# A change to a kernel

A Trainium2 kernel in raw Bass. Each change is traced through the code before it is run; then its result is given, and at the end why.

## The inputs

From the reference program:

~~~python
D_MODEL = 1024
BATCH = 1
SEQ = 512
DEPTH = 1
ATTN_HEADS = 8
HEAD_DIM = 64
ATTN_WIDTH = ATTN_HEADS * HEAD_DIM
MOBA_BLOCK = 256
MOBA_TOPK = 3
MOBA_QCHUNK = 128
REL_BUCKETS = 32
REL_MAX_DISTANCE = 2048
GMLP_WIDTH = D_MODEL // 2
GMLP_GROUPS = 8
GMLP_GROUP_DIM = GMLP_WIDTH // GMLP_GROUPS
GMLP_CHUNK = 128
PEER_HEADS = 8
PEER_NKEYS = 128
PEER_EXPERTS = PEER_NKEYS * PEER_NKEYS
PEER_QDIM = 128
PEER_HALF = PEER_QDIM // 2
PEER_TOPK = 16
PEER_TOKCHUNK = 128
IN_WIDTH = 3 * ATTN_WIDTH + 2 * GMLP_WIDTH + 2 * D_MODEL
NORM_EPS = 1e-6
NEG_INF = -1e30
kernel_name = "hybrid_moba_gmlp_peer_block"
_drawn_inputs = setup_inputs
def setup_inputs(seed: int = 0) -> dict:
    key = jax.random.key(seed)
    ks = jax.random.split(key, 24)
    f32 = jnp.float32
    L = DEPTH
    def nrm(k, shape, scale):
        return jax.random.normal(k, shape, f32) * scale
    return {
        "x": nrm(ks[0], (BATCH, SEQ, D_MODEL), 1.0),
        "c": nrm(ks[1], (BATCH, D_MODEL), 1.0),
        "ada_w": nrm(ks[2], (L, D_MODEL, 6 * D_MODEL), 0.5 * D_MODEL ** -0.5),
        "ada_b": nrm(ks[3], (L, 6 * D_MODEL), 0.02),
        "pre_g1": 1.0 + nrm(ks[4], (L, D_MODEL), 0.02),
        "post_g1": 1.0 + nrm(ks[5], (L, D_MODEL), 0.02),
        "w_in": nrm(ks[6], (L, D_MODEL, IN_WIDTH), D_MODEL ** -0.5),
        "gmlp_ln_g": 1.0 + nrm(ks[7], (L, GMLP_WIDTH), 0.02),
        "gmlp_ln_b": nrm(ks[8], (L, GMLP_WIDTH), 0.02),
        "gmlp_w_s": nrm(ks[9], (L, GMLP_GROUPS, GMLP_CHUNK, GMLP_CHUNK), GMLP_CHUNK ** -0.5),
        "gmlp_b_s": 1.0 + nrm(ks[10], (L, GMLP_GROUPS, GMLP_CHUNK), 0.02),
        "rel_bias": nrm(ks[11], (REL_BUCKETS, ATTN_HEADS), 0.5),
        "w_branch_attn": nrm(ks[12], (L, ATTN_WIDTH, D_MODEL), ATTN_WIDTH ** -0.5),
        "w_branch_gmlp": nrm(ks[13], (L, GMLP_WIDTH, D_MODEL), GMLP_WIDTH ** -0.5),
        "w_out": nrm(ks[14], (L, D_MODEL, D_MODEL), D_MODEL ** -0.5),
        "pre_g2": 1.0 + nrm(ks[15], (L, D_MODEL), 0.02),
        "post_g2": 1.0 + nrm(ks[16], (L, D_MODEL), 0.02),
        "peer_w_query": nrm(ks[17], (L, D_MODEL, PEER_HEADS * PEER_QDIM), D_MODEL ** -0.5),
        "peer_sub_keys": nrm(ks[18], (L, 2, PEER_NKEYS, PEER_HALF), PEER_HALF ** -0.5),
        "peer_u": nrm(ks[19], (L, PEER_EXPERTS, D_MODEL), D_MODEL ** -0.5),
        "peer_v": nrm(ks[20], (L, PEER_EXPERTS, D_MODEL), D_MODEL ** -0.5),
    }
def setup_inputs(seed=0):
    import zlib
    import numpy as np
    out = dict(_drawn_inputs(seed))
    spreads = {}
    factors = {'gmlp_ln_g': 3.466, 'gmlp_ln_b': 3.648, 'gmlp_b_s': 2.87, 'post_g2': 8.0}
    for name, (base, spread) in spreads.items():
        noise = np.random.default_rng([zlib.crc32(name.encode()), seed]).standard_normal(out[name].shape)
        drawn = base * np.exp(spread * noise) if base else spread * noise
        out[name] = jnp.asarray(drawn.astype(out[name].dtype))
    for name, factor in factors.items():
        out[name] = (out[name] * factor).astype(out[name].dtype)
    return out
~~~

## The kernel

This version passes the check below. Parts that the changes do not touch are left out, as marked.

~~~python
from contextlib import ExitStack
import math
import numpy as np
import concourse.bass as bass
from concourse import mybir
P = 128
D = 1024
S = 512
NT = S // P
KD = D // P
HALF = 512
H, DH = 8, 64
AW = H * DH
GW = D // 2
G, GD = 8, 64
BUCKETS, MAX_DIST = 32, 2048
PH, NK, QD = 8, 128, 128
# ... lines 18 to 31 left out
BLOCKS = [("in", b) for b in IN_ORDER] + [(kind, b) for kind in ("branch", "out") for b in range(2)]
# ... lines 33 to 43 left out
def jobs_of(p):
    (kind, b), q = PAIRS[p]
    if kind == "in":
# ... lines 47 to 55 left out
ROWS = GRP + XGRP
DT = NT - 1
EX = P // 2
# ... lines 59 to 64 stand in the diff
OWN, SPLIT = NT - 1, NT - 2
POOL_ROWS = 2
def bucket_onehot():
# ... lines 68 to 76 left out
    at = 4 + 2 * h if h < 4 else 8 + h
# ... lines 78 to 84 left out
def place(jobs, some):
    for n, job in enumerate(jobs):
        JOBS.setdefault(job, len(JOBS))
        b = some[n % len(some)]
        PLACES[job] = (b, _used[b])
        _used[b] += 1
# ... lines 91 to 96 left out
for _p in range(2, 20):
    place(begun([_p]), (LOW, HIGH)[_p // 4 % 2])
    if ada_behind(_p) is not None:
        place([("ada", ada_behind(_p))], (((HIGH, LOW)[_p // 4 % 2])[3 if _p % 4 == 3 else 2],))
place(begun(fillers(0, 2)), HIGH)
place([("mix", q) for q in range(4)] + [("s", 0, i) for i in range(NT)], LOW)
place([("gT", t) for t in range(NT)], LOW)
_n = 0
for _h in range(H):
    place([("s", _h + 1, i) for i in range(NT) if _h + 1 < H], [(_n + i) % 4 for i in range(4)])
    _n += NT if _h + 1 < H else 0
    place(begun(pairs_before(_h)), HIGH)
    place([("pT", _h, i) for i in range(NT)], [(_n + i) % 4 for i in range(4)])
    _n += NT
    place(begun(pairs_behind(_h)), HIGH)
    place([("pv", _h)], [_n % 4])
    _n += 1
place(begun(range(36, 38)), HIGH)
place(begun(range(38, 40)), LOW)
place(begun(range(40, 42)), HIGH)
place(begun(range(42, 44)), LOW)
_rest = [("mT", t, f) for t in range(NT) for f in range(2)] + [("y", t, f) for t in range(2) for f in range(2)] \
    + [("h2T", 0, f) for f in range(2)] + [("pq", 0, f) for f in range(2)] + [("sc", 0, q) for q in range(4)] \
    + [("y", 2, f) for f in range(2)] \
    + [("h2T", 1, f) for f in range(2)] + [("pq", 1, f) for f in range(2)] + [("sc", 1, q) for q in range(4)] \
    + [("y", 3, f) for f in range(2)] \
    + [("kT", 0)] + [("h2T", 2, f) for f in range(2)] + [("pq", 2, f) for f in range(2)] + [("h2T", 3, f) for f in range(2)]
# ... lines 124 to 130 stand in the diff
def build(nc, x, c, ada_w, ada_b, rows_g, w_in, ln_gb, w_s, b_s, rel, w_branch, w_out, w_query, keys,
  u_exp, u_by_key, v_exp, hot, ident_in, anti_in, out):
    bias_dram = nc.dram_tensor("bias_scratch", [H, 2 * S], F32, kind="Internal").ap()
    ctx = ExitStack()
    with ctx:
        def sb(name, shape, dt=F32):
            return ctx.enter_context(nc.sbuf_tensor(name, shape, dt))
        def sem(name):
            return ctx.enter_context(nc.semaphore(name))
        base_byte = -(-nc.sbuf_base // 64) * 64
        def at(name, kb, shape, dt=F32):
            t = nc.alloc_sbuf_tensor_at(name, shape, dt, offset=base_byte + int(kb * 1024))
            return t[tuple(slice(None) for _ in shape)]
# ... lines 144 to 187 left out
        h2T = at("h2T", 119.5, [P, KD, S])
# ... lines 189 to 215 left out
        h2_hi = at("h2_hi", split_at, [P, KD, DS], F32R)
        h2_lo = at("h2_lo", split_at + 10, [P, KD, DS], F32R)
        picksT = at("picksT", 178.5, [P, 3, DS])
        h2x = at("h2x", 203.5, [P, D])
        idx_by = at("idx_by", 182.25, [P, NK // GRP, ROWS], U32)
        ex_picks = at("ex_picks", 183, [P, 2, EX])
        gate_by = at("gate_by", 175.5, [P, NK // GRP, ROWS])
# ... lines 223 to 229 left out
        staged = [at("staged0", 35.5, [P, NK, P]), at("staged1", 99.5, [P, NK, P]), at("staged2", 67.5, [P, NK, EX])]
        u_raw = at("u_raw", 35.5, [P, STEP, KD, P])
        v_raw = at("v_raw", 51.5, [P, STEP, D])
        w_row = at("w_row", 131.5, [P, STEP, DS])
        u_hi = at("u_hi", 137.5, [P, 2, KD, P], F32R)
        u_lo = at("u_lo", 145.5, [P, 2, KD, P], F32R)
        v_hi = at("v_hi", 153.5, [P, 2, D], F32R)
        v_lo = at("v_lo", 161.5, [P, 2, D], F32R)
        gel = at("gel", 169.5, [P, 2, DS])
        gated = at("gated", 172.5, [P, 2, DS])
        g_both = at("g_both", 177, [P, 2, DS, 2], F32R)
# ... lines 241 to 246 stand in the diff
        y_parts = at("y_parts", 111.5, [P, D])
        junk3 = at("junk3", 115.5, [P, D])
# ... lines 249 to 252 left out
        def y_bank(t, f):
            return (banks[2 * t + f] if t < DT - 1 else banks[6 + f])[:, :]
# ... lines 255 to 268 left out
        ccol, ecol, scol = cols(164, KD), cols(172, KD), cols(180, KD)
# ... lines 270 to 275 left out
        banks = [ctx.enter_context(nc.psum_tensor(f"bank{i}", [P, HALF], F32)) for i in range(8)]
        bank_full = [sem(f"bank_full{i}") for i in range(8)]
        bank_free = [sem(f"bank_free{i}") for i in range(8)]
# ... lines 279 to 295 left out
        x_in = [sem(f"x_in{t}") for t in range(NT)]
        c_in, col_in, gains_in, ident_landed, ln_in, ws_in, bs_in = (
            sem(n) for n in ("c_in", "col_in", "gains_in", "ident_landed", "ln_in", "ws_in", "bs_in"))
        ada_b2_in = sem("ada_b2_in")
        ada_in = [[sem(f"ada_in{r}_{half}") for half in range(2)] for r in range(3)]
        hot_in, rel_in, rel_mask, bias_out, bias_in, keys_in = (
            sem(n) for n in ("hot_in", "rel_in", "rel_mask", "bias_out", "bias_in", "keys_in"))
        blk_in = [[sem(f"blk_in{r}_{half}") for half in range(2)] for r in range(RING)]
        w_hi_done, w_lo_done, pairs_used, h_scaled, h_hi_done, h_lo_done, xn_ready = (
            sem(n) for n in ("w_hi_done", "w_lo_done", "pairs_used", "h_scaled", "h_hi_done", "h_lo_done", "xn_ready"))
        ya_copied, ya_hi_done, ya_lo_done, yg_copied, yg_hi_done, yg_lo_done = (
            sem(n) for n in ("ya_copied", "ya_hi_done", "ya_lo_done", "yg_copied", "yg_hi_done", "yg_lo_done"))
        cond_exp, cond_ready, sq_ready, rstd_ready, pool_const, pool_chain, dve_chain = (
            sem(n) for n in ("cond_exp", "cond_ready", "sq_ready", "rstd_ready", "pool_const", "pool_chain",
                             "dve_chain"))
        v_var, v_rs, v_normed, ws_masked, yg_ready, max_ready, exp_ready, p_ready = (
            sem(n) for n in ("v_var", "v_rs", "v_normed", "ws_masked", "yg_ready", "max_ready",
                             "exp_ready", "p_ready"))
        merged, x_new, h2_ready, idx_ready = (sem(n) for n in ("merged", "x_new", "h2_ready", "idx_ready"))
        wq_in, expd_ready, h2_hi_done, h2_lo_done, picks_ready, hot1_act, hot2_pool, hots_dve, apart_done = (
            sem(n) for n in ("wq_in", "expd_ready", "h2_hi_done", "h2_lo_done", "picks_ready", "hot1_act",
                             "hot2_pool", "hots_dve", "apart_done"))
        w_full, w_staged, picks_copied = sem("w_full"), sem("w_staged"), sem("picks_copied")
        picked, merge_read, own_gelu_done = (
            sem(n) for n in ("picked", "merge_read", "own_gelu_done"))
        w_stored = [sem(f"w_stored{i}") for i in range(2)]
        x_saved, x_returned = sem("x_saved"), sem("x_returned")
        u_raw_in, v_raw_in, w_row_in = ([sem(f"{n}{q}") for q in range(STEP)]
                                        for n in ("u_raw_in", "v_raw_in", "w_row_in"))
        u_hi_done, u_lo_done, v_hi_done, v_lo_done, a_full, gel_done, gated_done, g_hi_done, g_lo_done, v_done = (
            sem(n) for n in ("u_hi_done", "u_lo_done", "v_hi_done", "v_lo_done", "a_full", "gel_done",
                             "gated_done", "g_hi_done", "g_lo_done", "v_done"))
        y_full, y_squared, y_normed = sem("y_full"), sem("y_squared"), sem("y_normed")
        h2x_in, ex_ready, ex_in, ex_placed = (sem(n) for n in ("h2x_in", "ex_ready", "ex_in", "ex_placed"))
        fold_ready, parts_copied, folded = sem("fold_ready"), sem("parts_copied"), sem("folded")
        idx_u_set, idx_v_set, u_rows_in, v_rows_in, u_rows_used, v_rows_used = (
# ... lines 332 to 337 stand in the diff
        w_dram = nc.dram_tensor("w_scratch", [P, NK, DS - EX], F32, kind="Internal").ap()
        x_dram = nc.dram_tensor("x_scratch", [S, D], F32, kind="Internal").ap()
# ... lines 340 to 347 stand in the diff
            def __getitem__(self, b):
                at_b = slice(b, b + 1) if isinstance(b, int) else bass.ds(b, 1)
# ... lines 350 to 356 stand in the diff
                multiplied(eng, jobs[-1])
            else:
# ... lines 359 to 372 left out
        def w_src(kind, b):
            return sources[kind][:, b * HALF:(b + 1) * HALF].rearrange("(k p) n -> p k n", p=P)
        block = ctx.enter_context(nc.Block())
        @block.sync
        def _(sp):
# ... lines 378 to 400 left out
            for t in range(NT):
                sp.dma_start(xr[:, t, :], x[0, t * P:(t + 1) * P, :]).then_inc(x_in[t], 16)
# ... lines 403 to 430 left out
            for t in range(NT):
                sp.dma_start(xr[:, t, :], x[0, t * P:(t + 1) * P, :]).then_inc(x_in[t], 16)
            multiplied(sp, *group("ba"), *group("bg"))
# ... lines 434 to 442 stand in the diff
                sp.wait_ge(w_staged, DS_GROUPS * t + hi // 4)
                sp.dma_start(w_dram[:, :, t * P + lo:t * P + hi], staged[t][:, :, lo:hi]).then_inc(signal, 16)
# ... lines 445 to 451 stand in the diff
            sp.wait_ge(picks_ready, SPLIT + 1)
            sp.wait_ge(ex_ready, 1)
            for half in range(2):
                rows, cut = slice(half * EX, (half + 1) * EX), slice(half * EX, (half + 1) * EX)
                sp.dma_start(ex_picks[rows, 0], starts[EX:P, cut]).then_inc(ex_in, 16)
                sp.dma_start(ex_picks[rows, 1], picks[SPLIT][EX:P, 2, cut]).then_inc(ex_in, 16)
# ... lines 458 to 480 stand in the diff
            sp.dma_start(out[0, OWN * P:(OWN + 1) * P, :], acc0).then_inc(out_stored, 16)
            for t in range(DT):
# ... lines 483 to 488 left out
        def _(pool):
# ... lines 490 to 527 left out
            def gather(n, part, table, rows, ix, ix_set, landed):
                slots = slice(part * PART, (part + 1) * PART)
                at_n = slice(n, n + 1) if isinstance(n, int) else bass.ds(n, 1)
                pool.tensor_copy(ix[:, slots], idx_by[:, at_n, slots].rearrange("p o s -> p (o s)")).then_inc(ix_set[part], 1)
                pool.wait_ge(ix_set[part], n + 1)
                pool.nop().then_inc(pool_passed, 1)
                for s in range(part * PART, (part + 1) * PART):
                    pool.indirect_dma_start(out=rows[s], out_offset=None, in_=table,
                                            in_offset=bass.IndirectOffsetOnAxis(ap=ix[:, s:s + 1], axis=0))\
                        .then_inc(landed[part], 16)
# ... lines 538 to 541 left out
            def gate_rows(n, g, to, token, some):
# ... lines 543 to 556 left out
                for j in some:
# ... lines 558 to 562 left out
            pool.wait_ge(h2_ready, NT)
# ... lines 564 to 566 left out
            with pool.Fori(EARLY // 4, ALL_GROUPS // 4) as m:
# ... lines 568 to 570 left out
            multiplied(pool, *group("h2T"))
            pool.wait_ge(idx_ready, 1)
            pool.wait_ge(w_stored[1], 32)
# ... lines 574 to 579 stand in the diff
                for part in range(2):
                    pool.wait_ge(u_rows_used[part], n + 1)
                    pool.nop().then_inc(pool_passed, 1)
                    gather_u(n + 1, part)
                for part in range(2):
                    pool.wait_ge(v_rows_used[part], n + 1)
                    pool.nop().then_inc(pool_passed, 1)
                    gather_v(n + 1, part)
            with pool.Fori(0, N_STEP - 1) as n:
# ... lines 589 to 599 left out
        def _(pe):
# ... lines 601 to 604 left out
            def full(last, *job):
                last.then_inc(bank_full[PLACES[job][0]], 1)
            def product(job, pairs):
                o = start(*job)
                for k, (a, b) in enumerate(pairs):
                    last = pe.matmul(o[:, :], a, b, start=(k == 0), stop=(k == len(pairs) - 1))
                full(last, *job)
            def transposes(job, blocks):
                o = start(*job)
                for k, a in enumerate(blocks):
                    last = pe.transpose(o[:, k * P:(k + 1) * P], a, ident[:, :])
# ... lines 616 to 630 left out
            def columns(b):
# ... lines 632 to 635 left out
                for j in range(4):
                    last = pe.matmul(o[:, j:j + 1], sums[:, n % 2, j * P:(j + 1) * P], ones[:, 0:1], start=True, stop=True)
                full(last, "col", b)
            def pair(p, some=range(4)):
                block, q = PAIRS[p]
                jobs, first, last_pair = jobs_of(p)
# ... lines 642 to 652 left out
                for j, job in enumerate(jobs):
# ... lines 654 to 657 left out
                    for c in range(2):
# ... lines 659 to 663 left out
                        for n, (a, b) in enumerate(terms):
                            last = pe.matmul(o[:, :], a, b, start=(first and c == 0 and n == 0),
# ... lines 666 to 668 left out
                if not last_pair and 3 in some:
                    last.then_inc(pairs_used, 1)
# ... lines 671 to 699 left out
            for q in range(4):
                o = start("mix", q)
                for e in range(2):
                    g = 2 * q + e
                    last = pe.matmul(o[:, e * 256:(e + 1) * 256], wsT[:, g, :], zv[:, :, g * GD:(g + 1) * GD],
# ... lines 705 to 713 left out
            for h in range(H):
# ... lines 715 to 729 left out
                for j in range(NT):
                    last = pe.matmul(o[r0:r0 + DH, j * P:S], va[:, j, h * DH:(h + 1) * DH],
# ... lines 732 to 750 left out
            def h2_across(t):
                pe.wait_ge(h2_ready, t + 1)
                for f in range(2):
                    transposes(("h2T", t, f), [h2[t][:, (4 * f + k) * P:(4 * f + k + 1) * P] for k in range(4)])
            def query(t, n):
                f, j = n // 4, n % 4
                o = start("pq", t, f) if j == 0 else bank("pq", t, f)
                for k in range(KD):
                    last = pe.matmul(o[:, j * P:(j + 1) * P], wq[:, f, k, j * P:(j + 1) * P],
# ... lines 760 to 762 left out
            def match_keys(t, some=range(4)):
                for f in sorted({q // 2 for q in some}):
                    stored(pe, ("pq", t, f))
                for q in some:
                    o = start("sc", t, q)
                    for e in range(2):
                        last = pe.matmul(o[:, e * 256:(e + 1) * 256], pqT[:, 2 * q + e, :], skb,
# ... lines 770 to 774 left out
            def across(t):
                h2_across(t)
                stored(pe, ("h2T", t, 0), ("h2T", t, 1))
# ... lines 778 to 795 left out
            stored(pe, *[j for j in JOBS if j not in BESIDE and JOBS[j] >= JOBS["h2T", 3, 1] - 7])
            def spread(g, place, ones, gates):
# ... lines 798 to 801 left out
                    pe.wait_ge(w_staged, g - 1)
                for j in range(4):
# ... lines 804 to 809 stand in the diff
                spread(g, g, first_hot1[g % 2], first_hot2[g % 2])
                if g < len(WITH_GROUP):
                    step, t, n = WITH_GROUP[g]
                    if step == "query":
# ... lines 814 to 819 stand in the diff
            stored(pe, ("kT", 1), ("kT", 2))
            with pe.Fori(EARLY // 4, ALL_GROUPS // 4) as m:
                for q in range(4):
                    pe.wait_ge(hots_dve, m * 4 + (q - (EARLY - 1)))
# ... lines 824 to 831 stand in the diff
                for k in range(KD):
                    pe.matmul(o, u_hi[:, r, k], h2_hi[:, k], start=(k == 0), stop=False)
# ... lines 834 to 840 stand in the diff
                both = g_both[:, r, DS - EX:DS].rearrange("p t a -> p (t a)")
                for f in range(2):
                    o, half = banks[2 * (DT - 1) + f][:, :], slice(f * HALF, (f + 1) * HALF)
                    pe.matmul(o, both, v_hi[:, r, half], start=is_first, stop=False)
                    last = pe.matmul(o, both, v_lo[:, r, half], start=False, stop=is_last)
                if is_last:
                    last.then_inc(y_full, 1)
                for t in range(DT - 1):
                    hi, lo = (g_both[:, r, t * P:(t + 1) * P, a] for a in range(2))
                    for f in range(2):
                        o, half = banks[2 * t + f][:, :], slice(f * HALF, (f + 1) * HALF)
                        pe.matmul(o, hi, v_hi[:, r, half], start=is_first, stop=False)
                        pe.matmul(o, hi, v_lo[:, r, half], start=False, stop=False)
                        last = pe.matmul(o, lo, v_hi[:, r, half], start=False, stop=is_last)
                    if is_last:
                        last.then_inc(y_full, 1)
                if not is_last:
                    last.then_inc(v_done, 1)
# ... lines 859 to 875 stand in the diff
            for f in range(2):
                half = slice(f * HALF, (f + 1) * HALF)
                pe.matmul(banks[6 + f][EX:P, :], fold[:, 1], acc_x[:, half], start=True, stop=True)
                pe.wait_ge(parts_copied, f + 1)
                pe.matmul(banks[6 + f][0:EX, :], fold[:, 0], y_parts[:, half], start=True, stop=True).then_inc(folded, 1)
        @block.scalar
        def _(act):
# ... lines 883 to 892 left out
            for t in range(NT):
                act.wait_ge(x_in[t], 16)
                squares(0, t, xr[:, t, :], junk)
            for f in range(2):
                o = take(act, "ext", f)
                act.activation(ext[:, f * HALF:(f + 1) * HALF], o[0:H, :], ACT.Copy).then_inc(free("ext", f), 1)
            for t in range(NT):
                act.wait_ge(rstd_ready, t + 1)
                act.activation(nat[:, t, :], xr[:, t, :], ACT.Copy, scale=rstd(0, t)).then_inc(xn_ready, 1)
            for t in range(NT):
                for f in range(2):
                    o = take(act, "xT", t, f)
                    act.activation(quads(xnT, t, f), four(o), ACT.Copy).then_inc(free("xT", t, f), 1)
            def high(p):
# ... lines 907 to 910 left out
                act.activation(w_hi[hi_slot(p)], ring[:, SLOT[block], 2 * q:2 * q + 2], ACT.Copy).then_inc(w_hi_done, 1)
            def rows_high(q):
                act.wait_ge(h_scaled, q + 1)
                act.activation(hT_hi[:, 2 * q:2 * q + 2], xnT[:, 2 * q:2 * q + 2], ACT.Copy).then_inc(h_hi_done, 1)
            def bias_rows(heads):
                for h in heads:
                    o = take(act, "bt", h)
                    act.activation(bias[:, h, :], o[:, :], ACT.Copy).then_inc(free("bt", h), 1)
            def out_of_banks(b):
                for j in range(4):
                    o = take(act, "in", b, j)
                    done = free("in", b, j)
                    if b == 0:
                        act.activation(qT[:, j, :], o[:, :], ACT.Copy, scale=DH ** -0.5).then_inc(done, 1)
                    elif b < 3:
                        act.activation((kT, va)[b - 1][:, j, :], o[:, :], ACT.Copy).then_inc(done, 1)
                    else:
                        act.activation((zu, zv)[b - 3][:, j, :], o[:, :], ACT.Gelu_apprx_tanh).then_inc(done, 1)
# ... lines 929 to 965 left out
            for h in range(H):
# ... lines 967 to 983 left out
                act.activation(ya_raw[r0:r0 + DH, h // 2, :], o[r0:r0 + DH, :], ACT.Copy).then_inc(free("pv", h), 1)
                if h < 4:
                    high(27 + 2 * h)
                if h % 2 == 1:
                    stored(act, ("pv", h - 1), ("pv", h))
                    act.activation(ya_hi[:, h // 2], ya_raw[:, h // 2], ACT.Copy).then_inc(ya_hi_done, 1)
                if h in (0, 2):
                    half = slice(h, h + 2)
                    stored(act, *group("gT"))
                    act.activation(yg_hi[:, half], yg_raw[:, half], ACT.Copy).then_inc(yg_hi_done, 1)
            for p in range(38, 44):
                high(p)
            for t in range(NT):
                for f in range(2):
# ... lines 998 to 1000 left out
                    act.activation(quads(mT, t, f), four(o), ACT.Copy, scale=0.5).then_inc(free("mT", t, f), 1)
# ... lines 1002 to 1025 left out
            def h2_across(t):
                for f in range(2):
                    o = take(act, "h2T", t, f)
                    act.activation(quads(h2T, t, f), four(o), ACT.Copy).then_inc(free("h2T", t, f), 1)
            def query(t, f):
# ... lines 1031 to 1033 left out
                act.activation(pqT[:, 4 * f:4 * f + 4, :], four(o), ACT.Copy).then_inc(free("pq", t, f), 1)
            def match_keys(t, some=range(4)):
# ... lines 1036 to 1039 left out
                for q in some:
                    o = take(act, "sc", t, q)
                    act.activation(scores[:, t % 2, 2 * q:2 * q + 2, :], o[:, :].rearrange("p (e k) -> p e k", e=2),
                                   ACT.Copy).then_inc(free("sc", t, q), 1)
# ... lines 1044 to 1068 left out
            def stage(g, r, t, at_token):
# ... lines 1070 to 1072 left out
                act.activation(staged[t][:, :, tokens], o, ACT.Copy).then_inc(w_staged, 1)
            def stages(t, lo, hi):
                with act.Fori(lo, hi) as m:
# ... lines 1076 to 1089 left out
            act.wait_ge(h2_ready, NT)
# ... lines 1091 to 1094 left out
            first_hots(0)
            first_hots(1)
            query(2, 1)
# ... lines 1098 to 1103 stand in the diff
                if step == "query" and n in (3, 7):
                    query(t, n // 4)
                elif step == "match":
# ... lines 1107 to 1112 left out
            act.activation(h2_hi, h2T[:, :, 0:DS], ACT.Copy).then_inc(h2_hi_done, 1)
# ... lines 1114 to 1118 left out
            act.wait_ge(ex_in, 64)
            multiplied(act, ("kT", 1), *group("pq"))
# ... lines 1121 to 1156 stand in the diff
            act.wait_ge(w_stored[1], 32)
            act.wait_ge(w_staged, ALL_GROUPS)
            u_high(0, 0)
# ... lines 1160 to 1178 stand in the diff
            act.wait_ge(y_full, 1)
            for f in range(2):
                act.activation(y_parts[:, f * HALF:(f + 1) * HALF], banks[2 * (DT - 1) + f][:, :], ACT.Copy)\
# ... lines 1182 to 1192 left out
        def _(dve):
# ... lines 1194 to 1206 left out
            dve.tensor_copy(gain1_col, o[:, 2 * KD:3 * KD]).then_inc(free("colT"), 1)
# ... lines 1208 to 1380 left out
            def x_step(t):
                dve.wait_ge(rstd_ready, NORM_NO[1, t])
                dve.wait_ge(x_in[t], 32)
                link(dve.scalar_tensor_tensor(nat[:, t, :], nat[:, t, :], rstd(1, t), mod(2), ALU.mult, ALU.mult))
                dve.tensor_tensor(xr[:, t, :], xr[:, t, :], nat[:, t, :], ALU.add).then_inc(x_new, 1)
            def h2_step(t):
# ... lines 1387 to 1389 left out
                dve.tensor_tensor(rows, rows, mod(3), ALU.add).then_inc(h2_ready, 1)
# ... lines 1391 to 1396 left out
            def pick(t):
                side = [scores[:, t % 2, n // 2, (n % 2) * NK:(n % 2 + 1) * NK] for n in range(2 * PH)]
                place, top_f = places_of(t)
# ... lines 1400 to 1463 left out
                first = starts.rearrange("p (h k) -> p h k", h=PH)
# ... lines 1465 to 1510 left out
            dve.wait_ge(h2_ready, 2)
# ... lines 1512 to 1525 left out
            dve.tensor_tensor(h2_lo, h2T[:, :, 0:DS], h2_hi.bitcast(F32), ALU.subtract).then_inc(h2_lo_done, 1)
            by_four = [picks[OWN][:, a].rearrange("p (n s) -> p n s", s=GRP) for a in range(3)]
            mine = (slice(0, 3, 2), slice(0, 2)), (slice(4, 6), slice(2, 4))
            for to, of in mine:
                ins = dve.scalar_tensor_tensor(idx_by[:, :, to], by_four[0][:, :, of], float(NK), by_four[1][:, :, of],
# ... lines 1531 to 1538 left out
            with dve.Fori(EARLY // 4, ALL_GROUPS // 4) as m:
                for r in range(4):
# ... lines 1541 to 1544 left out
                    for j in range(4 if r % 2 == 0 else 4 - POOL_ROWS):
                        token = bass.ds(m * 16 + (4 * r + j), 1)
                        ins = dve.tensor_scalar(hot2[r][:, j], lane, picksT[:, 1, token], picksT[:, 2, token],
# ... lines 1548 to 1582 stand in the diff
                rows_in = 16 * PART
                if q < 2:
                    dve.wait_ge(u_rows_in[part], n * rows_in + rows_in)
                    for s in slots:
                        ins = dve.scalar_tensor_tensor(u_rows[s], u_rows[s], 1.0, h2x if s in EXTRA else h2_own,
                                                       ALU.mult, ALU.mult, accum_out=dots[:, s:s + 1])
                    ins.then_inc(u_rows_used[part], 1)
                    return
                after_first = not isinstance(n, int) or n > 0
                if q == 2:
                    dve.wait_ge(own_gelu_done, n + 1)
                    if after_first:
                        dve.wait_ge(v_rows_used[1], n)
                    at_n = slice(n, n + 1) if isinstance(n, int) else bass.ds(n, 1)
                    dve.tensor_tensor(coef, dots_gelu, gate_by[:, at_n].rearrange("p o s -> p (o s)"), ALU.mult)\
                        .then_inc(coef_tick, 1)
                    dve.wait_ge(coef_tick, n + 1)
                dve.wait_ge(v_rows_in[part], n * rows_in + rows_in)
                for s in slots:
                    into = acc_x if s in EXTRA else acc0
                    if s == 1 and after_first:
                        dve.wait_ge(acc_tick, n * 4 - 1)
                    elif s == 1:
                        dve.wait_ge(ex_placed, 3)
                    elif s == 2:
                        dve.wait_ge(acc_tick, n * 4 + 1)
                    elif s == 3:
                        dve.wait_ge(acc_tick, n * 4 + 2)
                    elif s == 4:
                        dve.wait_ge(v_rows_used[0], n + 1)
                    elif s == 5:
                        dve.wait_ge(acc_tick, n * 4 + 4)
                    ins = dve.scalar_tensor_tensor(into, v_rows[s], coef[:, s:s + 1], into, ALU.mult, ALU.add)
                    ins.then_inc(v_rows_used[part] if s % PART == PART - 1 else acc_tick, 1)
            u_low(0, 0)
            u_low(1, 1)
            v_low(0, 0)
            dve.wait_ge(h2x_in, 32)
# ... lines 1621 to 1642 stand in the diff
            r = y_rstd[:, DT:DT + 1]
            link(dve.scalar_tensor_tensor(acc0, acc0, r, gate2, ALU.mult, ALU.mult))
            dve.tensor_tensor(acc0, x_back[:, OWN, :], acc0, ALU.add).then_inc(out_ready, 1)
# ... lines 1646 to 1654 left out
def kernel(x, c, ada_w, ada_b, pre_g1, post_g1, w_in, gmlp_ln_g, gmlp_ln_b, gmlp_w_s, gmlp_b_s, rel_bias,
# ... lines 1656 to 1660 left out
    keys = np.zeros((QD, 2 * NK), np.float32)
    for side in range(2):
        keys[side * half:(side + 1) * half, side * NK:(side + 1) * NK] = a(peer_sub_keys)[0, side].T
    arrays = {
        "x": a(x), "c": a(c)[0].reshape(KD, P).T, "ada_w": a(ada_w)[0], "ada_b": a(ada_b)[0],
# ... lines 1666 to 1681 left out
~~~

## The check

Each version is built for the chip and then run in the instruction-level simulator with its race detector on. The run must end, and the outputs must be finite and agree with the reference within bounds. A version can fail by a data race, a semaphore race, a deadlock, NaN or inf, wrong values, a read of memory that it has not written, or a refusal by the build. The simulator fills memory that was never written with NaN and refuses most reads of bytes that still belong to an earlier tile.

## Change 1, to the kernel above

~~~diff
--- before.py
+++ after.py
@@ -59,6 +59,19 @@
 DS = DT * P - EX
 STEP = 4
 N_STEP = NK // STEP
+RUN, AHEAD_AT = 16, 9
+N_RUN = NK // RUN
+def is_ahead(c):
+    return c % RUN == AHEAD_AT
+def computed(n, c):
+    runs, rest = divmod(c, RUN)
+    return n * (RUN - 1) + (runs * (RUN - 1) + rest - (rest > AHEAD_AT))
+def turn(n, c):
+    return n * (RUN // STEP) + (c // STEP + 1)
+def u_turn(n, c):
+    runs, rest = divmod(c, RUN)
+    fewer = int(rest % STEP == AHEAD_AT % STEP)
+    return n * (RUN // STEP - fewer) + (runs * (RUN // STEP - fewer) + rest // STEP + 1 - fewer * (rest > AHEAD_AT))
 CORNER = 4
 CANDS = CORNER * TOPK + (TOPK - CORNER) * CORNER
 EARLY = 28
@@ -124,7 +137,12 @@
 place(_rest, HIGH + LOW)
 BESIDE = [("sc", 2, q) for q in range(4)] + [("pq", 3, f) for f in range(2)] \
     + [("sc", 3, q) for q in range(4)] + [("kT", t) for t in range(1, DT)]
-place(BESIDE, range(6))
+place(BESIDE, range(4))
+AHEAD = [(k, part) for k in range(N_RUN) for part in range(4)]
+AHEAD_WITH = {}
+for _g in range(4, 28):
+    AHEAD_WITH[_g] = [AHEAD.pop(0) for _ in range(min(len(AHEAD), 1 if _g < 10 else 2))]
+AHEAD_OUT = {_g + 1: k for _g in AHEAD_WITH for k, part in AHEAD_WITH[_g] if part == 3}
 WITH_GROUP = [("match", 2, 0)] + [("query", 3, n) for n in range(PH)] + [("match", 3, 0)]
 NORMS = [(0, t) for t in range(NT)] + [(k, t) for t in range(NT) for k in (1, 2)]
 NORM_NO = {norm: n + 1 for n, norm in enumerate(NORMS)}
@@ -241,6 +259,9 @@
         u_rows = [at(f"u_rows{s}", 99.5 + 4 * s, [P, D]) for s in range(ROWS)]
         v_rows = [at(f"v_rows{s}", kb, [P, D]) for s, kb in enumerate((0, 4, 8, 12, 123.5, 127.5))]
         x_back = at("x_back", 35.5, [P, NT, D])
+        u_early = [at(f"u_early{s}", 4 * s, [P, KD, P]) for s in range(4)]
+        a_out = [at(f"a_out{s}", 28 + 1.25 * s, [P, DS]) for s in range(3)]
+        a_early = at("a_early", 32.5, [P, DS])
         acc_x = at("acc_x", 24, [P, D])
         fold = at("fold", 32, [P, 2, EX])
         y_out = at("y_out", 99.5, [P, DT, D])
@@ -332,6 +353,8 @@
             [sem(f"{n}{part}") for part in range(ROWS // PART)]
             for n in ("idx_u_set", "idx_v_set", "u_rows_in", "v_rows_in", "u_rows_used", "v_rows_used"))
         coef_tick, acc_tick = sem("coef_tick"), sem("acc_tick")
+        a_early_full, a_copied, a_saved, a_early_in = (
+            sem(n) for n in ("a_early_full", "a_copied", "a_saved", "a_early_in"))
         chunks_summed, mods_ready = sem("chunks_summed"), sem("mods_ready")
         out_ready, out_stored = sem("out_ready"), sem("out_stored")
         dve_tick, pool_passed, scores_read = sem("dve_tick"), sem("pool_passed"), sem("scores_read")
@@ -340,8 +363,6 @@
         DS_GROUPS = P // 4
         ALL_GROUPS = DS // 4
         v_rows_by = v_exp.rearrange("(i b) d -> b i d", b=NK)
-        def turn(j, q):
-            return j // STEP + 1
         class Blocks:
             def __init__(self, array, axis):
                 self.array, self.axis = array, axis
@@ -350,7 +371,10 @@
                 if self.axis == 0:
                     return self.array[at_b].rearrange("o p n -> (o p) n")
                 return self.array[:, at_b].rearrange("p o n -> p (o n)")
-        u_blocks, v_blocks, w_rows = Blocks(u_by_key, 0), Blocks(v_rows_by, 0), Blocks(w_dram, 1)
+        a_dram = nc.dram_tensor("a_scratch", [N_RUN, P, DS], F32, kind="Internal").ap()
+        u_blocks, v_blocks, w_rows, a_blocks = Blocks(u_by_key, 0), Blocks(v_rows_by, 0), Blocks(w_dram, 1), Blocks(a_dram, 0)
+        def early_landed(k):
+            return x_in[k % 4], 32 + 16 * (k // 4 + 1)
         def pair_done(eng, p):
             jobs, _, last = jobs_of(p)
             if last:
@@ -434,9 +458,20 @@
             for b in range(2):
                 sp.dma_start(wq[:, b], w_query[:, b * HALF:(b + 1) * HALF].rearrange("(k p) n -> p k n", p=P))\
                     .then_inc(wq_in, 16)
-            def load_experts(q, b):
+            def load_units(q, b):
                 sp.dma_start(u_raw[:, q].rearrange("p k e -> p (k e)"), u_blocks[b]).then_inc(u_raw_in[q], 16)
+            def load_values(q, b):
                 sp.dma_start(v_raw[:, q], v_blocks[b]).then_inc(v_raw_in[q], 16)
+            def load_ahead(k):
+                if k >= 4:
+                    sp.wait_ge(a_early_full, k - 3)
+                sp.dma_start(u_early[k % 4].rearrange("p k e -> p (k e)"), u_blocks[RUN * k + AHEAD_AT])\
+                    .then_inc(early_landed(k)[0], 16)
+            def save_ahead(k):
+                sp.wait_ge(a_copied, k + 1)
+                if k:
+                    sp.wait_ge(a_saved, 16 * k)
+                sp.dma_start(a_dram[k], a_out[k % 3]).then_inc(a_saved, 16)
             def load_gates(q, b):
                 sp.dma_start(w_row[:, q, 0:DS - EX], w_rows[b]).then_inc(w_row_in[q], 16)
             def store_gates(t, lo, hi, signal):
@@ -445,7 +480,16 @@
             sp.wait_ge(x_new, NT)
             for t in range(NT):
                 sp.dma_start(x_dram[t * P:(t + 1) * P, :], xr[:, t, :]).then_inc(x_saved, 16)
+            sp.wait_ge(x_saved, 16 * NT)
+            sp.wait_ge(h2_ready, NT)
+            for k in range(4):
+                load_ahead(k)
+            for k in range(4):
+                load_ahead(4 + k)
+                save_ahead(k)
             store_gates(0, 0, EX, w_stored[0])
+            for k in range(4, N_RUN):
+                save_ahead(k)
             sp.wait_ge(scores_read, NT)
             for half in range(2):
                 sp.dma_start(h2x[half * EX:(half + 1) * EX], h2[SPLIT][EX:P]).then_inc(h2x_in, 16)
@@ -458,23 +502,30 @@
             store_gates(0, EX, P, w_stored[0])
             sp.wait_ge(w_stored[0], 32)
             for q in range(STEP):
-                load_experts(q, q)
+                load_units(q, q)
+                load_values(q, q)
             store_gates(1, 0, EX, w_stored[1])
             store_gates(1, EX, P, w_stored[1])
             sp.wait_ge(w_stored[1], 32)
             for q in range(STEP):
                 load_gates(q, q)
-            def refill(n, q):
-                b = n * STEP + q
-                sp.wait_ge(u_lo_done, b + 1)
+            def refill(n, c):
+                b, q = n * RUN + c, c % STEP
                 sp.wait_ge(v_lo_done, b + 1)
                 sp.wait_ge(gated_done, b + 1)
-                load_experts(q, b + STEP)
+                if is_ahead(c + STEP):
+                    sp.dma_start(a_early, a_blocks[n + (c + STEP) // RUN]).then_inc(a_early_in, 16)
+                else:
+                    load_units(q, b + STEP)
+                load_values(q, b + STEP)
                 load_gates(q, b + STEP)
-            with sp.Fori(0, N_STEP - 1) as n:
-                for q in range(STEP):
-                    refill(n, q)
-            sp.wait_ge(u_lo_done, NK)
+            sp.wait_ge(a_saved, 16 * N_RUN)
+            with sp.Fori(0, N_RUN - 1) as n:
+                for place in range(RUN):
+                    refill(n, place)
+            for place in range(RUN - STEP):
+                refill(N_RUN - 1, place)
+            sp.wait_ge(u_lo_done, computed(N_RUN, 0))
             for t in range(NT):
                 sp.dma_start(x_back[:, t, :], x_dram[t * P:(t + 1) * P, :]).then_inc(x_returned, 16)
             sp.wait_ge(out_ready, 1)
@@ -574,6 +625,7 @@
             for part in range(2):
                 gather_u(0, part)
             pool.wait_ge(x_saved, 16 * NT)
+            pool.wait_ge(a_early_full, N_RUN)
             for part in range(2):
                 gather_v(0, part)
             def next_rows(n):
@@ -804,6 +856,16 @@
                     last = pe.matmul(banks[6 + place % 2][:, j * P:(j + 1) * P], ones[:, j], gates[:, j],
                                      start=True, stop=True)
                 last.then_inc(w_full, 1)
+            def first_ahead(k, part):
+                o = banks[4 + k % 2][:, 0:DS]
+                if part == 0:
+                    pe.wait_ge(*early_landed(k))
+                    if k >= 2:
+                        pe.wait_ge(a_copied, k - 1)
+                for d in (2 * part, 2 * part + 1):
+                    last = pe.matmul(o, u_early[k % 4][:, d], h2T[:, d, 0:DS], start=(d == 0), stop=(d == KD - 1))
+                if part == 3:
+                    last.then_inc(a_early_full, 1)
             for g in range(EARLY):
                 pe.wait_ge(hot1_act, g + 1)
                 pe.wait_ge(hot2_pool, g + 1)
@@ -814,6 +876,8 @@
                         query(t, n)
                     else:
                         match_keys(t)
+                for k, part in AHEAD_WITH.get(g, []):
+                    first_ahead(k, part)
             pe.wait_ge(w_staged, EARLY)
             picks_across(1)
             picks_across(2)
@@ -824,8 +888,11 @@
                     if q % 2 == 1:
                         pe.wait_ge(hot2_pool, m * 2 + (EARLY // 2 + q // 2 + 1))
                     spread(m * 4 + q, q, hot1[q], hot2[q])
-            def first(j, r):
-                pe.wait_ge(u_lo_done, j + 1)
+            def first(n, c):
+                if is_ahead(c):
+                    return
+                j, r = n * RUN + c, c % 2
+                pe.wait_ge(u_lo_done, computed(n, c + 1))
                 if not isinstance(j, int) or j >= 2:
                     pe.wait_ge(gel_done, j - 1)
                 o = banks[6 + r][:, 0:DS]
@@ -834,7 +901,8 @@
                     pe.matmul(o, u_hi[:, r, k], h2_lo[:, k], start=False, stop=False)
                     last = pe.matmul(o, u_lo[:, r, k], h2_hi[:, k], start=False, stop=(k == KD - 1))
                 last.then_inc(a_full, 1)
-            def second(j, r):
+            def second(n, c):
+                j, r = n * RUN + c, c % 2
                 pe.wait_ge(v_lo_done, j + 1)
                 pe.wait_ge(g_lo_done, j + 1)
                 is_first, is_last = (isinstance(j, int) and j == n for n in (0, NK - 1))
@@ -859,17 +927,17 @@
             pe.wait_ge(w_staged, ALL_GROUPS)
             pe.wait_ge(h2_lo_done, 1)
             first(0, 0)
-            for q in range(STEP):
-                first(q + 1, (q + 1) % 2)
-                second(q, q % 2)
-            with pe.Fori(1, N_STEP - 1) as n:
-                for q in range(STEP):
-                    first(n * STEP + (q + 1), (q + 1) % 2)
-                    second(n * STEP + q, q % 2)
-            for b in range(NK - STEP, NK):
-                if b + 1 < NK:
-                    first(b + 1, (b + 1) % 2)
-                second(b, b % 2)
+            for c in range(RUN):
+                first(0, c + 1)
+                second(0, c)
+            with pe.Fori(1, N_RUN - 1) as n:
+                for c in range(RUN):
+                    first(n, c + 1)
+                    second(n, c)
+            for c in range(RUN):
+                if c + 1 < RUN:
+                    first(N_RUN - 1, c + 1)
+                second(N_RUN - 1, c)
             pe.wait_ge(fold_ready, 1)
             pe.wait_ge(gel_done, NK)
             pe.wait_ge(v_rows_used[1], N_STEP)
@@ -1098,6 +1166,12 @@
             h2_across(3)
             for g in range(EARLY):
                 stage(g, g % 2, 0, 4 * g)
+                if g in AHEAD_OUT:
+                    k = AHEAD_OUT[g]
+                    act.wait_ge(a_early_full, k + 1)
+                    if k >= 3:
+                        act.wait_ge(a_saved, 16 * (k - 2))
+                    act.activation(a_out[k % 3], banks[4 + k % 2][:, 0:DS], ACT.Copy).then_inc(a_copied, 1)
                 if g + 2 < EARLY:
                     first_hots(g + 2)
                 step, t, n = WITH_GROUP[g] if g < len(WITH_GROUP) else (None, 0, 0)
@@ -1121,36 +1195,43 @@
             stages(1, 0, DS_GROUPS // 2)
             act.wait_ge(w_stored[0], 32)
             stages(2, 0, (ALL_GROUPS - 2 * DS_GROUPS) // 2)
-            def u_high(j, q):
-                r = q % 2
-                act.wait_ge(u_raw_in[q], 16 * turn(j, q))
+            def u_high(n, c):
+                if is_ahead(c):
+                    return
+                j, q, r = n * RUN + c, c % STEP, c % 2
+                act.wait_ge(u_raw_in[q], 16 * u_turn(n, c))
                 if not isinstance(j, int) or j >= 2:
-                    act.wait_ge(a_full, j - 1)
+                    act.wait_ge(a_full, computed(n, c - 1))
                 act.activation(u_hi[:, r], u_raw[:, q], ACT.Copy).then_inc(u_hi_done, 1)
-            def v_high(j, q):
-                r = q % 2
-                act.wait_ge(v_raw_in[q], 16 * turn(j, q))
+            def v_high(n, c):
+                j, q, r = n * RUN + c, c % STEP, c % 2
+                act.wait_ge(v_raw_in[q], 16 * turn(n, c))
                 if not isinstance(j, int) or j >= 2:
                     act.wait_ge(v_done, j - 1)
                 act.activation(v_hi[:, r], v_raw[:, q], ACT.Copy).then_inc(v_hi_done, 1)
-            def half_gates(j, q):
+            def half_gates(n, c):
+                j, q = n * RUN + c, c % STEP
                 at_j = slice(j, j + 1) if isinstance(j, int) else bass.ds(j, 1)
                 act.activation(w_row[:, q, DS - EX:DS], staged[SPLIT][:, at_j].rearrange("p o t -> p (o t)"), ACT.Copy)
-            def block_step(b, q):
-                r = q % 2
-                act.wait_ge(a_full, b + 1)
+            def block_step(n, c):
+                b, r = n * RUN + c, c % 2
+                if is_ahead(c):
+                    act.wait_ge(a_early_in, n * 16 + 16)
+                else:
+                    act.wait_ge(a_full, computed(n, c + 1))
                 if not isinstance(b, int) or b >= 2:
                     act.wait_ge(gated_done, b - 1)
-                act.activation(gel[:, r], banks[6 + r][:, 0:DS], ACT.Gelu_apprx_tanh).then_inc(gel_done, 1)
+                act.activation(gel[:, r], a_early if is_ahead(c) else banks[6 + r][:, 0:DS], ACT.Gelu_apprx_tanh)\
+                    .then_inc(gel_done, 1)
                 if not isinstance(b, int) or b + 2 < NK:
-                    u_high(b + 2, (q + 2) % STEP)
+                    u_high(n, c + 2)
                 act.wait_ge(gated_done, b + 1)
                 if not isinstance(b, int) or b >= 2:
                     act.wait_ge(v_done, b - 1)
                 act.activation(g_both[:, r, :, 0], gated[:, r], ACT.Copy).then_inc(g_hi_done, 1)
                 if not isinstance(b, int) or b + 1 < NK:
-                    v_high(b + 1, (q + 1) % STEP)
-                    half_gates(b + 1, (q + 1) % STEP)
+                    v_high(n, c + 1)
+                    half_gates(n, c + 1)
             def own_gelu(n):
                 act.wait_ge(u_rows_used[1], n + 1)
                 act.activation(dots_gelu, dots, ACT.Gelu_apprx_tanh).then_inc(own_gelu_done, 1)
@@ -1160,19 +1241,15 @@
             u_high(1, 1)
             v_high(0, 0)
             half_gates(0, 0)
-            for q in range(STEP):
-                block_step(q, q)
-                if q == 1:
-                    own_gelu(0)
-            with act.Fori(1, N_STEP - 1) as n:
-                for q in range(STEP):
-                    block_step(n * STEP + q, q)
-                    if q == 1:
-                        own_gelu(n)
-            for q in range(STEP):
-                block_step(NK - STEP + q, q)
-                if q == 1:
-                    own_gelu(N_STEP - 1)
+            def run(n):
+                for c in range(RUN):
+                    block_step(n, c)
+                    if c % STEP == 1:
+                        own_gelu(n * (RUN // STEP) + c // STEP)
+            run(0)
+            with act.Fori(1, N_RUN - 1) as n:
+                run(n)
+            run(N_RUN - 1)
             act.wait_ge(v_rows_used[1], N_STEP)
             act.wait_ge(sq_ready, sq[0])
             act.activation(junk3, acc0, ACT.Square, accum_out=y_sq[:, 2 * DT:2 * DT + 1]).then_inc(y_squared, 1)
@@ -1548,35 +1625,39 @@
                                                 ALU.is_equal, ALU.mult)
                     ins.then_inc(hots_dve, 1)
             divide(3)
+            dve.wait_ge(a_saved, 16 * N_RUN)
             link(dve.memset(acc0, 0.0))
             dve.wait_ge(picks_ready, NT)
             for to, of in mine:
                 ins = dve.tensor_copy(gate_by[:, :, to], by_four[2][:, :, of])
             ins.then_inc(ex_placed, 1)
             dve.tensor_copy(gate_by[:, :, 1:4:2], by_two[1]).then_inc(ex_placed, 1)
-            def u_low(j, q):
-                r = q % 2
-                dve.wait_ge(u_hi_done, j + 1)
+            def u_low(n, c):
+                if is_ahead(c):
+                    return
+                q, r = c % STEP, c % 2
+                dve.wait_ge(u_hi_done, computed(n, c + 1))
                 dve.tensor_tensor(u_lo[:, r], u_raw[:, q], u_hi[:, r].bitcast(F32), ALU.subtract)\
                     .then_inc(u_lo_done, 1)
-            def v_low(j, q):
-                r = q % 2
+            def v_low(n, c):
+                j, q, r = n * RUN + c, c % STEP, c % 2
                 dve.wait_ge(v_hi_done, j + 1)
                 dve.tensor_tensor(v_lo[:, r], v_raw[:, q], v_hi[:, r].bitcast(F32), ALU.subtract)\
                     .then_inc(v_lo_done, 1)
-            def block_step(b, q):
-                r = q % 2
+            def block_step(n, c):
+                b, q, r = n * RUN + c, c % STEP, c % 2
                 dve.wait_ge(gel_done, b + 1)
-                dve.wait_ge(w_row_in[q], 16 * turn(b, q))
+                dve.wait_ge(w_row_in[q], 16 * turn(n, c))
                 dve.tensor_tensor(gated[:, r], gel[:, r], w_row[:, q], ALU.mult).then_inc(gated_done, 1)
                 if not isinstance(b, int) or b + 2 < NK:
-                    u_low(b + 2, (q + 2) % STEP)
+                    u_low(n, c + 2)
                 dve.wait_ge(g_hi_done, b + 1)
                 dve.tensor_tensor(g_both[:, r, :, 1], gated[:, r], g_both[:, r, :, 0].bitcast(F32), ALU.subtract)\
                     .then_inc(g_lo_done, 1)
-            def next_values(b, q):
+            def next_values(n, c):
+                b = n * RUN + c
                 if not isinstance(b, int) or b + 1 < NK:
-                    v_low(b + 1, (q + 1) % STEP)
+                    v_low(n, c + 1)
             def own(n, q):
                 part = q % 2
                 slots = range(part * PART, (part + 1) * PART)
@@ -1621,22 +1702,19 @@
             dve.wait_ge(ex_placed, 2)
             dve.wait_ge(w_full, ALL_GROUPS)
             dve.memset(acc_x, 0.0).then_inc(ex_placed, 1)
-            for q in range(STEP):
-                block_step(q, q)
-                own(0, q)
-                next_values(q, q)
+            def blocks(n, some):
+                for c in some:
+                    block_step(n, c)
+                    own(n * (RUN // STEP) + c // STEP, c % STEP)
+                    next_values(n, c)
+            blocks(0, range(STEP))
             two = ident.rearrange("p (t a) -> p t a", a=2)
             dve.tensor_tensor(fold[:, 0], two[:, :, 0], two[:, :, 1], ALU.add)
             dve.tensor_tensor(fold[:, 1], ident[:, 0:EX], ident[:, EX:P], ALU.add).then_inc(fold_ready, 1)
-            with dve.Fori(1, N_STEP - 1) as n:
-                for q in range(STEP):
-                    block_step(n * STEP + q, q)
-                    own(n, q)
-                    next_values(n * STEP + q, q)
-            for q in range(STEP):
-                block_step(NK - STEP + q, q)
-                own(N_STEP - 1, q)
-                next_values(NK - STEP + q, q)
+            blocks(0, range(STEP, RUN))
+            with dve.Fori(1, N_RUN - 1) as n:
+                blocks(n, range(RUN))
+            blocks(N_RUN - 1, range(RUN))
             dve.wait_ge(v_rows_used[1], N_STEP)
             dve.wait_ge(y_normed, 1)
             dve.wait_ge(x_returned, 16 * NT)
~~~

### Trace

1. Hunks, in order.
- Constants RUN=16, AHEAD_AT=9, N_RUN=8; counters `computed`, `turn`, `u_turn`.
- BESIDE moves from six banks to banks 0-3; AHEAD tables added.
- New tiles: `u_early` 0-16 KiB, `a_out` 28-31.75, `a_early` 32.5-33.75.
- Four new semaphores; `a_dram` [8,128,320]; `early_landed` reuses `x_in`.
- SP: loads and saves ahead; refill without `u_lo_done`, in runs of 16; final wait changed.
- Pool: waits `a_early_full` 8.
- PE: `first_ahead` on banks 4/5; `first` skips c=9.
- ACT: copies to `a_out`; gel at c=9 reads `a_early`.
- DVE: waits `a_saved` 128 before the `acc0` memset; loops in runs.

2. Tables. DS = 3·128−64 = 320, so one [P, DS] row is 1280 B = 1.25 KiB. AHEAD has 32 items. Groups 4-9 take one each and groups 10-22 two each: 6+26=32. Part 3 of k=0 falls at g=7, k=1 at 10, k=2 at 12, then 14, 16, 18, 20, 22. AHEAD_OUT keys are 8, 11, 13, 15, 17, 19, 21, 23, all below EARLY=28, so each copy runs.

3. Does bank 4 or 5 still hold an earlier job when `first_ahead` starts? PE waits `stored` for all non-BESIDE jobs numbered from `JOBS["h2T",3,1] - 7`: the last eight jobs over eight banks, one per bank. Spread uses 6/7. BESIDE is now sc2 → 0-3, pq3 → 0,1, sc3 → 2,3,0,1, kT → 2,3. Closed for banks 4/5.

4. Can the tighter BESIDE banks lock up? pq3,0 in bank 0 starts at g=1 and needs sc2,0 freed, which ACT does with group 0. sc3,2 needs pq3,0 (ACT g=4) and sc3,3 needs pq3,1 (ACT g=8); PE asks at g=9 and waits for both pq stores there anyway. kT1 and kT2 follow sc3,0 and sc3,1. No cycle.

5. Accumulation in bank 4: the four parts of k spread over groups with start only at d=0. Other groups' matmuls go to other banks, so no start clears these bits. k=2 waits `a_copied` 1 (k=0 copied), k=7 waits 6 (k=5 copied). ACT reads bank 4+k%2 after `a_early_full` k+1, while PE may write only the other one. The main phase first writes 4/5 after PE waited `w_staged` 28, whose last stage ACT issues after all eight copies; the in-order ACT queue closes this.

6. SP circularity. Sequence: load0-3, load4 (full≥1), save0 (copied≥1), load5 (full≥2), save1, load6, save2, load7, save3, store_gates (w_staged≥16), save4-7. ACT's copy k=3 at g=15 waits a_saved 16 (save0); k=6 at g=21 waits 64 (save3); k=7 at g=23 waits 80, i.e. save4. Save4 needs w_staged 16 and a_copied 5 (ACT g=17). All are earlier. PE k=7 at g=21 needs load7, issued once full≥4 and save2 issued. Every needed event precedes, so no deadlock.

7. `x_in[k%4]` thresholds: each semaphore is at 32 after the second x load. k<4 waits 48, k≥4 waits 64. Load 4+k issues only after PE passed its 48 wait (`a_early_full` k+1). Earlier waits at 16 and 32 precede `h2_ready` 4. Different DMAs cannot meet one wait.

8. `u_early` bytes. Load k+4 waits full k+1, so PE's reads of the slot are done. `v_rows[0..3]` share 0-16 KiB; Pool waits `a_early_full` 8 before `gather_v(0)`, which also protects h2T under `v_rows[4]` at 123.5. Are the earlier occupants gone? SP waits `x_saved` 64 and `h2_ready` 4. The placement of xr and any scratch at 0-16 and 28-33.75 is in left-out lines.

9. `a_out`: slot k%3 is rewritten at k≥3 after a_saved 16(k−2), so save k−3 has landed. DVE waits 128 before `acc0`. `acc_x` ends at 28 and `fold` at 32.5, so neither overlaps `a_out` or `a_early`. `h2T` columns 0:320 are written by then, since step 3's `stored` covers h2T 2 and the earlier ones were used by their queries. Both matmul operands are plain F32 in SBUF, with output of 320 columns inside a bank.

10. Counters. computed(n,9)=15n+9, computed(n,10)=15n+9, computed(n,11)=15n+10, computed(n,16)=15n+15, computed(n,17)=15n+16: the number of computed blocks before c. `first(n,8)` waits 15n+9, `first(n,10)` waits 15n+10. Total `computed(8,0)`=120, matching SP's last wait before x_back covers u_raw.

11. u_raw slot 1 takes blocks 1, 5, 13, 17. u_turn gives 1, 2, 3+1−1=3, then for c=17 3+1=4. The other slots give n·4+c//4+1. The refill at c=5 brings `a_early` instead, and that at c=9 loads block 13 into slot 1. Counts match.

12. Removed `u_lo_done` in refill: may u_raw be overwritten while DVE reads it? For c≠9, gated(b) waits gel(b), which waits a_full through b, which waits `u_lo_done` through b. At c=9 the slot's last user is block 5, covered by the same chain. Closed by waits, without relying on queue order.

13. Double buffers around the skip. `u_high(n,11)` waits computed(n,10)=15n+9, finishing block 8, and u_hi[1] was last used by block 7. `u_low` follows `u_hi_done`. `first(n,11)` waits gel_done 16n+10; bank 7's last reader was block 7. `first(n,10)` waits gel 8. Fine.

14. `a_early`: the DMA for run n issues after gated_done 16n+6, beyond gel of (n−1,9); ACT waits 16n+16. Run 7's refill range(12) includes c=5 and loads block 7 of a_dram; SP waited a_saved 128 before reading a_dram. The row content is block 16k+9 on both sides.

15. Loops. Run 0, Fori 1..6, run 7 on PE, ACT and DVE; SP has Fori 0..6 then c=0..11, whose last load is block 127. PE's first(6,16) precomputes block 112, and run 7 stops at c+1<16. own(n·4+c//4, c%4) covers 0..31, so v_rows_used reaches 32. `place` is merely a local loop name in SP. In `second`, the generator's n shadows only inside itself, after j is formed.

16. Space: all new tiles sit at fixed addresses below existing ones. Printed semaphores plus four total roughly 160, against the 256 on the core, of which some are reserved.

17. Weighing: no printed line opens a race, a cycle or a wrong count. The riskiest new access is the load into `u_early` over bytes long idle before; `sp.wait_ge(x_saved, 16 * NT)` and `sp.wait_ge(h2_ready, NT)` close it so far as printed. What else lived at 28-33.75 remains unseen. The forecast is a pass.

Verdict before the run: it passes the check (chance of passing: 80 in 100).

### Result

The version deadlocked.

~~~text
DeadlockException: Deadlock detected!
simulate(): machine quiescent with 42 timeline(s) still parked — deadlock:
  core 0 I-1208: parked on SemWait { wait: SyncWait { sync_type: semaphore, id: 237, ant_name: Some("u_rows_used0"), wait_mode: sem_ge_reg, wait_value: None, wait_reg: Some("Pool_tmp_1205") }, receive_overhead_ns: 8 }
  core 0 I-3825: parked on SemWait { wait: SyncWait { sync_type: semaphore, id: 210, ant_name: Some("u_lo_done"), wait_mode: sem_ge_imm, wait_value: Some(2), wait_reg: None }, receive_overhead_ns: 29 }
~~~

## Trying a fix

The message prints two of 42 parked timelines. `u_lo_done` at least 2 is PE's `first(0, 1)`; `u_rows_used0` is Pool's `next_rows`, fed by DVE's `own`. The change gives `u_high` and `u_low` the parameters `(n, c)`, but the prologue calls keep `(1, 1)`, once (block, slot), now block 17. ACT's `u_high(1, 1)` waits `u_raw_in[1]` for 16·`u_turn(1, 1)` = 64 and then `a_full` for `computed(1, 0)` = 15; SP has loaded slot 1 once and cannot refill before `gated_done`. DVE's `u_low(1, 1)` waits `u_hi_done` for `computed(1, 2)` = 17. So block 1 is never split, and DVE reaches neither `block_step` nor `own`. Both calls must name run 0, place 1. Defaults or other counts would hide the wrong arguments; the `(0, 0)` calls are right.

~~~diff
--- before.py
+++ after.py
@@ -1239,5 +1239,5 @@
             act.wait_ge(w_staged, ALL_GROUPS)
             u_high(0, 0)
-            u_high(1, 1)
+            u_high(0, 1)
             v_high(0, 0)
             half_gates(0, 0)
@@ -1697,5 +1697,5 @@
                     ins.then_inc(v_rows_used[part] if s % PART == PART - 1 else acc_tick, 1)
             u_low(0, 0)
-            u_low(1, 1)
+            u_low(0, 1)
             v_low(0, 0)
             dve.wait_ge(h2x_in, 32)
~~~

`u_high(0, 1)` waits 16 on `u_raw_in[1]` and nothing on `a_full`; `u_low(0, 1)` waits `u_hi_done` 2 and raises `u_lo_done` to 2, which frees PE, and DVE goes on to `block_step` and `own`. No bytes or semaphores are added. The run already passed the ahead phase. The loops have yet to run: the skip at place 9, `a_early` and the 120 total count out on paper, so a second fault there, or over left-out placements, is the remaining risk. Chance of passing: 87 in 100.

The patched version passed the check.

The run confirms the repair in the simulator; the patched version was not run on a chip. It cures the fault: ACT and DVE now split block 1 at startup, and the run got through the loops, the skip at place 9 included. It adds no wait and gives up no overlap or part of the change. The two edits were run together, so neither was tested alone.

## Why change 1 failed

The deciding rule is arithmetic in the code: a call's arguments fix its threshold, and that count must be reachable without the waiting engine's own later steps. Before the change `turn(1, 1)` gave 1, and `u_low` took its first argument as a block number. Both lines are needed, since either engine's unreachable wait alone stops startup. A chip would hang too (not run): the Trainium skill's page on debugging hangs lists unsatisfiable semaphore waits as a cause.

The trace in hindsight. Steps 13 and 15 went wrong by omission. Step 13 tried the new waits only at the skipped place, and step 15 listed "Run 0, Fori 1..6, run 7" and the loops, leaving out the startup calls in front of them. Whether every caller matched the new signatures was not checked.

The diff prints `u_high(1, 1)` as unchanged context, and the kernel prints `u_low(1, 1)` before `v_low(0, 0)`. Putting n = 1, c = 1 into the new formulas shows the fault before any run.

Step 17's denial of "a cycle or a wrong count" is therefore false, and so is its forecast of a pass. Step 6 examined only the early phase for deadlock, and its order there is not contradicted. Step 16's "roughly 160" semaphores was an estimate without a shown sum. The recounted tables and formulas in steps 2, 10 and 11 hold.

To carry over. When a change gives a helper's positional arguments a new meaning, evaluate every call, startup calls in unchanged lines included, and compare each resulting wait with the increments that can arrive while that engine stands at it.
